# A change to a kernel

A Trainium2 kernel in Tile. Each change is traced through the code before it is run; then its result is given, and at the end why.

## The inputs

From the reference program:

~~~python
D_MODEL = 1024
BATCH = 1
SEQ = 256
DEPTH = 1
CHUNK = 64
Q_BLOCK = 128
EPS = 1e-6
FOX_HEADS = 4
FOX_DIM = 128
GDN_HEADS = 4
GDN_DK = 128
GDN_DV = 128
GDN_CONV = 4
SB_HEADS = 4
SB_DIM = 128
MEM_TOKENS = 256
MEM_HEADS = 4
MEM_DIM = 128
D_FF = 2816
FFN_CONV = 3
N_BRANCH = 3
FOX_W = FOX_HEADS * FOX_DIM
GDN_KW = GDN_HEADS * GDN_DK
GDN_VW = GDN_HEADS * GDN_DV
SB_W = SB_HEADS * SB_DIM
MEM_W = MEM_HEADS * MEM_DIM
IN_SPLITS = (
    FOX_W, FOX_W, FOX_W, FOX_HEADS,
    GDN_KW, GDN_KW, GDN_VW, GDN_HEADS, GDN_HEADS, GDN_VW,
    SB_W, SB_W, SB_W,
    N_BRANCH * D_MODEL,
)
N_IN = sum(IN_SPLITS)
D_MIX = D_MODEL
N_ATTN_HEADS = 8
ATTN_HEAD_DIM = 64
D_ATTN = N_ATTN_HEADS * ATTN_HEAD_DIM
D_POOL = D_MIX - D_ATTN
POOL_WINDOWS = (2, 4, 8, 16)
N_POOL_GROUPS = len(POOL_WINDOWS)
POOL_GROUP_DIM = D_POOL // N_POOL_GROUPS
D_IN = 3 * D_ATTN + D_POOL
MOBA_BLOCK = 256
MOBA_TOPK = 3
Q_CHUNK = 32
N_MEM = 256
XA_HEADS = 4
XA_HEAD_DIM = D_MODEL // XA_HEADS
def setup_inputs(seed=0):
    out = dict(first_inputs(seed))
    for name, value in second_inputs(seed + 1).items():
        if name != "x":
            out[name + "_2"] = value
    return out
def setup_inputs(seed=0):
    import zlib
    import numpy as np
    out = dict(_drawn_inputs(seed))
    spreads = {}
    factors = {'norm_mix': 3.277,
     'fox_qnorm': 8.0,
     'fox_knorm': 8.0,
     'gdn_onorm': 6.936,
     'gate_bias': 8.0,
     'norm_xq': 8.0,
     'norm_mem': 8.0,
     'mq_norm': 8.0,
     'mk_norm': 8.0,
     'norm_ffn': 12.602,
     'ffn_conv_b': 24.774,
     'ffn1_pre_g_2': 64.0,
     'ffn1_post_g_2': 64.0,
     'mix_pre_g_2': 48.081,
     'pool_scale_2': 56.432,
     'mix_post_g_2': 54.945,
     'xa_pre_g_2': 8.0,
     'mem_g_2': 6.633,
     'xa_post_g_2': 63.22,
     'ffn2_pre_g_2': 64.0,
     'ffn2_post_g_2': 64.0}
    for name, (base, spread) in spreads.items():
        noise = np.random.default_rng([zlib.crc32(name.encode()), seed]).standard_normal(out[name].shape)
        drawn = base * np.exp(spread * noise) if base else spread * noise
        out[name] = __import__('jax').numpy.asarray(drawn.astype(out[name].dtype))
    for name, factor in factors.items():
        out[name] = (out[name] * factor).astype(out[name].dtype)
    return out
~~~

## The kernel

This version passes the check below. Parts that the changes do not touch are left out, as marked.

~~~python
import numpy as np
import concourse.bass as bass
import concourse.tile as tile
from concourse import mybir
F32 = mybir.dt.float32
F32R = mybir.dt.float32r
AF = mybir.ActivationFunctionType
ALU = mybir.AluOpType
AX = mybir.AxisListType
PSUM = bass.MemoryType.PSUM
P = 128
T = 256
D = 1024
DFF = 2816
NFF = DFF // P
# ... lines 16 to 33 left out
LIMIT = {"s2": 6, "pat": 5, "s1": 3, "row": 4}
SLACK = 0.15
LN_EXP = "natural_log_exp_and_others"
# ... lines 37 to 39 left out
        out[name] = (n, w)
        n += w
    return out, n
VEC, NVEC = columns((
    ("eps1", 1), ("eps128", 1), ("eps4", 1), ("sgn", 1), ("rowbias", 1), ("alog", 1), ("norm_mix", 8),
    ("ones", P),
# ... lines 46 to 52 stand in the diff
))
NVEC0 = VEC["ones"][0]
CON, NCON = columns((
    ("ident", P), ("rst", T), ("m1l", P), ("u1", P), ("uinc", P),
    ("y2", 64), ("y4", 64), ("y8", 64), ("y16", 64), ("y32", 64),
    ("negtri", P), ("negones", P), ("sb01", P), ("sbneg", 384),
    ("foxm", 384), ("alibi", 384), ("cnt", 4 * 16),
))
def const_tables():
    c = np.zeros((P, NCON), np.float32)
    def put(name, a):
        o, w = CON[name]
        c[:, o:o + w] = np.asarray(a, np.float32).reshape(P, w)
    i = np.arange(P)
    r, q = i[:, None], i[None, :]
    put("ident", r == q)
    rst = np.zeros((P, T))
    rst[0:4] = 1
    rst[64:68] = (np.arange(T) % 64 != 0)[None]
# ... lines 72 to 79 left out
    put("negones", -np.ones((P, P)))
    put("sb01", r < q)
    strict = np.where(r < q, 0.0, NEG)
    put("sbneg", np.concatenate([strict, np.zeros((P, P)), strict], 1))
    inc = np.where(q <= r, 0.0, NEG)
    put("foxm", np.concatenate([inc, np.zeros((P, P)), inc], 1))
    rel0 = np.where(q <= r, q - r, NEG)
    put("alibi", np.concatenate([rel0, (q - r) - P, rel0], 1))
    t = np.arange(16)
    put("cnt", np.broadcast_to(np.stack([1.0 / np.minimum(t + 1, w) for w in (2, 4, 8, 16)])
                               .astype(np.float32)[None], (P, 4, 16)))
    return c
class Pace:
# ... lines 93 to 110 left out
    def cells(ap):
        row = ap.ap[0][0]
        lo = ap.offset % row if row else 0
        hi = lo + sum(s * (n - 1) for s, n in list(ap.ap)[1:])
        return ap.tensor.name, lo // 64, hi // 64
    def ready(self, *aps):
        t = 0.0
        for ap in aps:
            n, a, b = self.cells(ap)
            d = self.due.get(n, {})
            t = max([t] + [d.get(i, 0.0) for i in range(a, b + 1)])
        return t
    def issue(self, eng, op, args, kwargs):
        aps = [a for a in list(args) + list(kwargs.values()) if hasattr(a, "tensor")]
        if eng == "dma":
            out = args[0]
            n = 1
            for _, w in list(out.ap):
# ... lines 129 to 132 left out
        else:
            size = lambda a: int(np.prod([w for _, w in list(a.ap)[1:]]))
            n = max(size(a) for a in aps) if aps else 0
            cols = sum(1 for a in aps[1:] if size(a) == 1 and n > 1)
            start = max(self.free[eng], self.ready(*aps[1:]) + self.HOP if len(aps) > 1 else 0.0)
# ... lines 138 to 152 left out
            if aps:
# ... lines 154 to 161 left out
        if kwargs.get("accum_out") is not None:
            outs.append(kwargs["accum_out"])
# ... lines 164 to 168 left out
        for a in aps:
# ... lines 170 to 187 left out
    def tile(self, key, bufs, t):
        ring = self.rings.setdefault(key, [])
        if len(ring) >= bufs and key[1] in ("wh", "wl", "raw", "pmm", "sq", "rb"):
            self.base[t.tensor.name] = self.used.get(ring[-bufs], 0.0) + self.HOP
        ring.append(t.tensor.name)
        return t
class Tiles:
    def __init__(self, pace, pool, bufs):
        self.pace, self.pool, self.bufs = pace, pool, bufs
    def tile(self, shape, dt, tag=None, bufs=None, name=None):
        kw = {k: v for k, v in (("tag", tag), ("bufs", bufs)) if v is not None}
        return self.pace.tile((id(self), tag or name), bufs or self.bufs, self.pool.tile(shape, dt, name=name, **kw))
# ... lines 200 to 211 left out
class Act:
    def __init__(self, K, nk, tag):
        n4 = (nk + 3) // 4
        self.his = [K.a4(F32R, tag) for _ in range(n4)]
        self.los = [K.a4(F32R, tag) for _ in range(n4)]
# ... lines 217 to 224 left out
class Job:
    def __init__(self, loads, ncols, act, done, kind="a", ready=None, rev=False, kper=None):
# ... lines 227 to 229 left out
        self.kind = kind
        self.ready = ready
        self.name = loads[0]
        self.ps = None
# ... lines 234 to 236 left out
        for name, c, nk in loads:
            kb = 0
            while kb < nk:
                ka, kb = kb, min(nk, kb + (kper.pop(0) if kper else 1024 // ncols))
                self.pieces.append({"src": (name, c, ka * ncols, kb * ncols), "k": (k0 + ka, k0 + kb), "job": self})
            k0 += nk
        if rev:
# ... lines 244 to 248 left out
class Stream:
    def __init__(self, K):
        self.K = K
# ... lines 252 to 254 left out
        self.ld = self.sp = 0
        self.loading = self.busy = False
        self.pcs = []
    def spawn(self, gen):
        th = Thread(gen)
        self.threads.append(th)
        self.advance(th)
        return th
# ... lines 263 to 272 left out
        while any(t in self.threads for t in ths):
# ... lines 274 to 301 left out
        self.pcs = []
# ... lines 303 to 319 left out
    def start_of(self, pc):
        job = pc["job"]
        act = job.act.v
        ks = range(*pc["k"])
        if act is None or not all(k in act.has_hi for k in ks):
            return None
        if job not in self.begun:
# ... lines 327 to 352 left out
    def products(self, pc):
        K, job = self.K, pc["job"]
# ... lines 355 to 397 left out
class Kern:
# ... lines 399 to 404 left out
        self.live = {k: [0.0] * m for k, m in LIMIT.items()}
    def nm(self, s):
        self.n += 1
        return f"{s}_{self.n}"
    def V(self, name, j=0):
        o, _ = VEC[name]
# ... lines 411 to 414 left out
    def C(self, name):
        o, w = CON[name]
        return self.con[:, o:o + w]
    def a4(self, dt=F32, tag="a4"):
        bufs = {"a4": 12, "g": 12, "sg": 2}[tag]
        return self.p["a"].tile([P, 4, T], dt, tag=tag, bufs=bufs, name=self.nm(tag))
    def g4(self):
        return self.a4(F32, "g")
    def room(self, **n):
        for k, m in n.items():
            while True:
                t = sorted(self.live[k])
                if len(t) >= m and t[m - 1] <= self.nc.now + SLACK:
                    break
                yield t[m - 1] if len(t) >= m else None
    def drop(self, **n):
        for k, m in n.items():
            self.live[k] += [self.nc.last + self.nc.HOP] * m
# ... lines 433 to 443 left out
    def tiny(self, w):
        return self.p["tiny"].tile([P, w], F32, tag=f"tiny{w}", name=self.nm("tiny"))
    def pmm(self):
        return self.p["pmm"].tile([P, 2, T], F32, tag="pmm", name=self.nm("pmm"))
    def pat(self):
        t = self.take("pat")
        return self.nc.begin(self.p["pat"].tile([P, 512], F32, tag="pat", name=self.nm("pat")), t)
    def mm(self, out, lhsT, rhs, start, stop):
        return self.nc.tensor.matmul(out, lhsT, rhs, start=start, stop=stop, skip_group_check=True)
    def tt(self, out, a, b, op, eng=None):
        (eng or self.nc.vector).tensor_tensor(out, a, b, op=op)
    def table(self, name):
        self.nc.scalar.preload_act_table_set(name)
    def load_weight(self, pc):
        name, c, a, b = pc["src"]
        raw = self.p["raw"].tile([P, 1024], F32, tag="raw", name=self.nm("raw"))
        pc["raw"] = raw[:, :b - a]
        self.nc.sync.dma_start(pc["raw"], self.w[name][c][:, a:b])
    def split_weight(self, pc):
        _, _, a, b = pc["src"]
# ... lines 464 to 467 left out
        self.nc.vector.tensor_tensor(lo, pc["raw"], hi.bitcast(F32), op=ALU.subtract)
        pc["hl"] = hi, lo
    def new_act(self, nk, tag="a4"):
        return Act(self, nk, tag)
# ... lines 472 to 490 left out
        q = self.p["sq"].tile([P, 2, T], F32, tag="sq", name=self.nm("sq"))
# ... lines 492 to 502 left out
    def sq_rows(self, st, box, eps="eps1", scale=1.0 / D, urgent=False, col=False):
        nc = self.nc
        while st["adds"] or not (urgent or "last" in st):
            yield
        yield nc.ready(st["acc"] if urgent else st["last"])
        yield from self.room(s1=1)
        one = self.s1()
        if urgent:
            nc.gpsimd.tensor_tensor(one, st["acc"][:, 0, :], st["acc"][:, 1, :], op=ALU.add)
            while "last" not in st:
                yield
            parts = [one, st["last"][:, 0, :], st["last"][:, 1, :]]
        else:
            nc.gpsimd.tensor_tensor(st["acc"], st["acc"], st["last"], op=ALU.add)
            nc.gpsimd.tensor_tensor(one, st["acc"][:, 0, :], st["acc"][:, 1, :], op=ALU.add)
            parts = [one]
            yield
        yield from self.room(pat=1)
        ps = self.pat()
        for i, a in enumerate(parts):
            if i == 1:
                yield nc.ready(a)
            self.mm(ps[:, :T], self.ones(), a, i == 0, i == len(parts) - 1)
        w = T
        if col:
            for t in range(2):
                for i, a in enumerate(parts):
                    self.mm(ps[:, T + t:T + t + 1], a[:, t * P:t * P + P], self.ones()[:, 0:1],
                            i == 0, i == len(parts) - 1)
            w = T + 2
        self.drop(s1=1)
        yield
        rb = self.p["rb"].tile([P, T + 2], F32, tag="rb", name=self.nm("rb"))
        nc.scalar.activation(rb[:, :w], ps[:, :w], AF.Ln, scale=scale, bias=self.V(eps))
        nc.scalar.activation(rb[:, :w], rb[:, :w], AF.Exp, scale=-0.5)
        self.drop(pat=1)
        box.v = rb
    def headnorm(self, src, dst, g, scale, eps, a=0, b=4):
        nc = self.nc
        js = [slice(i, i + 2) for i in range(a, b, 2)]
        yield from self.room(s2=len(js))
# ... lines 544 to 563 left out
    def rb2(self, rb, n=2):
        return rb[:, None, 0:T].to_broadcast([P, n, T])
    def softmax_pv(self, src, kind, causal, scale, vs, outs):
# ... lines 567 to 578 left out
        yield from self.room(s2=1)
        pr = self.s2().rearrange("p a b -> p (a b)")
        sm = self.tiny(2)
        for qb, o, w in segs:
            nc.scalar.activation(pr[:, o:o + w], src[:, o:o + w], AF.Exp, bias=mx[:, qb:qb + 1],
                                 scale=scale, accum_out=sm[:, qb:qb + 1])
# ... lines 585 to 590 left out
        yield from self.room(pat=1)
        pt = self.pat()
# ... lines 593 to 595 left out
                nc.tensor.transpose(pt[:, d:d + P], pr[:, o + kb * P:o + kb * P + P], self.C("ident"))
        self.drop(s2=1)
        yield
        yield from self.room(s2=1)
# ... lines 600 to 605 left out
        self.drop(pat=1)
        yield
        yield from self.room(pat=1)
# ... lines 609 to 614 left out
        self.drop(s2=1)
# ... lines 616 to 620 left out
        self.drop(pat=1)
def fox_head(K, h, q, k, v, crow, y):
    nc = K.nc
    yield from K.room(pat=1)
    ps = K.pat()
# ... lines 626 to 630 left out
    yield from K.room(s2=1)
    t = K.s2().rearrange("p a b -> p (a b)")[:, :384]
    nc.vector.scalar_tensor_tensor(t, ps[:, :384], P ** -0.5, K.C("foxm"), op0=ALU.mult, op1=ALU.add)
    K.drop(pat=1)
# ... lines 635 to 643 left out
    yield from K.room(pat=1)
    ps = K.pat()
# ... lines 646 to 649 left out
    yield from K.room(s2=2)
    e, sp = flat(K.s2()), flat(K.s2())
    nc.scalar.activation(e, z, AF.Abs)
    nc.scalar.activation(e, e, AF.Exp, scale=-1.0)
    nc.scalar.activation(e, e, AF.Ln, bias=1.0)
# ... lines 655 to 661 left out
    K.drop(s2=2)
    yield
    yield from K.room(s2=1)
    a = flat(K.s2())
    K.tt(a, z, K.C("sbneg"), ALU.add)
    K.drop(pat=1)
# ... lines 668 to 670 left out
    yield from K.room(pat=1)
# ... lines 672 to 674 left out
    K.drop(s2=1)
# ... lines 676 to 678 left out
    yield from K.room(pat=1)
    ps = K.pat()
# ... lines 681 to 692 left out
    yield from K.room(pat=1)
    ps = K.pat()
# ... lines 695 to 697 left out
    yield from K.room(s2=1)
    t = K.s2().rearrange("p a b -> p (a b)")[:, :384]
    nc.vector.scalar_tensor_tensor(t, K.C("alibi"), 2.0 ** -(hh + 1), ps[:, :384], op0=ALU.mult, op1=ALU.add)
    K.drop(pat=1)
# ... lines 702 to 708 left out
    yield from K.room(pat=1)
    ps = K.pat()
# ... lines 711 to 724 left out
    K.drop(pat=1)
class Gdn:
    def __init__(self, K):
        self.K = K
        self.gated = False
    def rows(self, ps, rb):
        K, nc = self.K, self.K.nc
# ... lines 732 to 745 left out
        K.drop(row=1)
        nc.vector.tensor_scalar(v[R], v[R], m[R], None, op0=ALU.mult)
        nc.vector.tensor_tensor_scan(c[R], K.C("rst")[R], v[R], 0.0, ALU.mult, ALU.add)
        K.drop(row=1)
# ... lines 750 to 752 left out
        G = slice(64, 68)
# ... lines 754 to 761 left out
    def gates(self):
        K, nc = self.K, self.K.nc
        c, tl, v8 = self.c, self.tl, self.v8
        ident = K.C("ident")
        yield from K.room(pat=1)
# ... lines 767 to 771 left out
        K.drop(row=1)
        yield
        cols = K.p["tiny"].tile([P, 4, 4, 2], F32, tag="cols", bufs=1, name=K.nm("cols"))
        pcv = pc.rearrange("p (a t m) -> p a m t", a=2, t=2)
        lb, gc, be, tail = (cols[:, i] for i in range(4))
# ... lines 777 to 779 left out
        K.drop(pat=1)
        nc.vector.tensor_tensor(be, lb, gc, op=ALU.add)
        yield
        ecol = K.p["tiny"].tile([P, 4, 4, 2], F32, tag="ecol", bufs=1, name=K.nm("ecol"))
# ... lines 784 to 786 left out
        yield from K.room(pat=1)
# ... lines 788 to 793 left out
        self.egl = K.p["tiny"].tile([P, 4, 4], F32, tag="egl", bufs=1, name=K.nm("egl"))
        nc.scalar.activation(self.egl, pg[:, :16].rearrange("p (h n) -> p h n", h=4), AF.Exp)
        K.drop(pat=1)
# ... lines 797 to 822 left out
        K.drop(row=1)
# ... lines 824 to 833 left out
        K, nc = self.K, self.K.nc
# ... lines 835 to 843 left out
    def main(self, q, k, v, done):
        K, nc, v8 = self.K, self.K.nc, self.v8
        ident = K.C("ident")
# ... lines 847 to 851 left out
        def tokens(src, t):
            yield nc.ready(src)
            yield from K.room(pat=1)
            pt = K.pat()
# ... lines 856 to 859 left out
            cb = lambda col: col[:, :, t:t + 1].to_broadcast([P, 4, P])
# ... lines 861 to 863 left out
            else:
                nc.vector.tensor_tensor(vb4[:, :, t, :], p4, cb(self.eb), op=ALU.mult)
            K.drop(pat=1)
# ... lines 867 to 869 left out
        sides = [K.st.spawn(tokens(*x)) for x in ((k, 0), (k, 1), (v, 0), (v, 1))]
        LT, M, MT, attn = self.Eb, self.Em, self.Eu, self.Ec
        for j in range(2):
            for rhs, outs in ((k, (M, MT, LT)), (q, (attn,))):
                yield nc.ready(rhs)
                yield from K.room(pat=1)
# ... lines 876 to 883 left out
                K.drop(pat=1)
        idb = ident[:, None, :].to_broadcast([P, 8, P])
# ... lines 886 to 891 left out
        def turned(m8, mt8, s):
            odd = lambda a: a.rearrange("p i (b two s) -> p (i b) two s", two=2, s=s)[:, :, 1, :]
            pts = []
            for j in range(2):
                yield from K.room(pat=1)
                pts.append(K.pat())
                for i in range(4):
                    nc.tensor.transpose(pts[j][:, i * P:i * P + P], m8[:, 4 * j + i, :], ident)
            yield
            for j in range(2):
                nc.scalar.activation(odd(mt8[:, 4 * j:4 * j + 4, :]),
                                     odd(pts[j].rearrange("p (i m) -> p i m", i=4)), AF.Copy)
                K.drop(pat=1)
        lt8, m8, mt8 = v8(LT), v8(M), v8(MT)
        for s in (2, 4, 8, 16, 32):
            halves = lambda a: a.rearrange("p i (b two s) -> p i b two s", two=2, s=s)
            flat = lambda a: a.rearrange("p i b s -> p (i b) s")
            Y = K.g4()
            y8 = v8(Y)
            nc.gpsimd.memset(flat(halves(y8)[:, :, :, 1, :]), 0.0)
            yield from K.room(pat=1)
# ... lines 913 to 916 left out
            if s > 2:
                side = K.st.spawn(turned(m8, mt8, s // 2))
            yield nc.ready(py)
            msk = K.C(f"y{s}").rearrange("p (b s) -> p b s", s=s)
            msk = msk[:, None].to_broadcast([P, 8, 64 // s, s])
            nc.vector.tensor_tensor(halves(y8)[:, :, :, 0, :], py.rearrange("p (i b s) -> p i b s", i=8, s=s), msk,
                                    op=ALU.mult)
            K.drop(pat=1)
            yield
            pv = lambda a: a.rearrange("p (i s) -> p i s", s=s)
            while side in K.st.threads:
                yield
            yield nc.ready(y8, mt8)
            yield from K.room(pat=1)
# ... lines 931 to 943 left out
            K.drop(pat=1)
            yield
        while any(t in K.st.threads for t in sides):
            yield
        U, WT = K.g4(), K.g4()
        vb8, kb8 = v8(vb), v8(kbe)
        for j in range(2):
            yield nc.ready(vb, kbe, MT)
            yield from K.room(pat=2)
# ... lines 953 to 957 left out
            nc.scalar.activation(f2(U, j), pu, AF.Copy)
            nc.vector.tensor_copy(f2(WT, j), pw)
            K.drop(pat=2)
        yield nc.ready(U, WT)
        done.add("inverse")
        O = K.g4()
        vn = K.g4().rearrange("p h (t m) -> p h t m", t=2)
        U4 = U.rearrange("p h (t m) -> p h t m", t=2)
        S = None
        for n in range(4):
# ... lines 968 to 971 left out
            if S is not None:
                vnew = vn[:, :, t, :]
                yield from K.room(pat=1)
# ... lines 975 to 977 left out
                if n < 3:
                    yield from K.room(s2=1)
                    Sn = K.s2().rearrange("p a b -> p (a b)")
                    g4 = self.egl[:, :, n:n + 1].to_broadcast([P, 4, P])
                    nc.gpsimd.tensor_tensor(Sn.rearrange("p (h m) -> p h m", h=4),
                                            S.rearrange("p (h m) -> p h m", h=4), g4, op=ALU.mult)
# ... lines 984 to 986 left out
                K.drop(pat=1)
                yield nc.ready(vn[ps, :, t, :])
            if n < 3:
                yield from K.room(pat=1)
# ... lines 991 to 993 left out
            yield from K.room(pat=1)
# ... lines 995 to 1000 left out
            if n < 3:
                yield nc.ready(pS)
                if S is None:
                    yield from K.room(s2=1)
                    Sn = K.s2().rearrange("p a b -> p (a b)")
                    nc.vector.tensor_copy(Sn, pS)
                else:
                    nc.vector.tensor_tensor(Sn, Sn, pS, op=ALU.add)
                    K.drop(s2=1)
                K.drop(pat=1)
                S = Sn
            yield nc.ready(po)
            nc.scalar.activation(O[:, :, cs], po[:, :256].rearrange("p (h m) -> p h m", h=4), AF.Copy)
            K.drop(pat=1)
# ... lines 1015 to 1017 left out
        K.drop(s2=1)
# ... lines 1019 to 1021 left out
def model(K, aps):
    nc = K.nc
    p = K.p
    st = K.st = Stream(K)
# ... lines 1026 to 1029 left out
    def job(loads, ncols, act, cb, **kw):
        jobs.append(Job(loads, ncols, act, cb, **kw))
# ... lines 1032 to 1035 left out
    held = set()
    def free_half(j, box):
        return lambda: None if j in held or box.v is None else nc.ready(box.v)
    def wait(*names):
        while not all(n in done for n in names):
            yield
    def group(name, n, cb):
        left = [n]
        def f(ps, j):
            cb(ps, j)
            done.add(f"{name}.{j}")
            left[0] -= 1
            if left[0] == 0:
                done.add(name)
# ... lines 1050 to 1053 left out
    def fm(w, c0, n, act, rb, dst, name, scale=None, **kw):
        def put(ps, j):
            if scale is None:
                K.tt(dst(2 * j), ps[0], K.rb2(rb.v), ALU.mult)
            else:
                for i in range(2):
                    nc.vector.scalar_tensor_tensor(dst(2 * j)[:, i, :], ps[0][:, i, :], scale, rb.v[:, 0:T],
                                                   op0=ALU.mult, op1=ALU.mult)
        g = group(name, n, put)
        def one(j, **kw):
            job([(w, c0 + j, 8)], 256, act, lambda ps: g(ps, j), ready=known(rb), **kw)
        return one
    def tm(w, c0, n, act, rb, dst, name, **kw):
        def put(ps, j):
            for t in range(2):
                nc.scalar.activation(dst(j)[:, t, :], ps[0][:, t, :], AF.Copy, scale=rb.v[:, T + t:T + t + 1])
        g = group(name, n, put)
        def one(j):
            job([(w, c0 + j, 8)], 256, act, lambda ps: g(ps, j), kind="b", ready=known(rb), **kw)
        return one
    class Lazy:
        def __init__(self, make):
            self.make, self.t = make, None
        def __call__(self):
            if self.t is None:
                self.t = self.make()
            return self.t
    def pair_of(*lz):
# ... lines 1082 to 1087 stand in the diff
        def part(q, m):
            if nact.v is None:
                nact.v = K.new_act(8)
            xs = x[:, m:m + 2, :]
            K.tt(xs, xs, q, ALU.add)
            yield
            for e in range(2):
                K.split_hi(nact.v, m + e, x[:, m + e, :], K.V(gain, m + e))
            yield
            for e in range(2):
                K.split_lo(nact.v, m + e, x[:, m + e, :], K.V(gain, m + e))
            yield from K.sq_add(sq, xs)
        def cb(ps, j):
            if not begun:
                begun.append(j)
                K.table(LN_EXP)
                st.spawn(K.sq_rows(sq, rb, col=col))
            st.spawn(part(ps[0], 2 * j))
        for j in range(n):
            job(loads_of(j), 256, act, lambda ps, j=j: cb(ps, j))
# ... lines 1108 to 1114 stand in the diff
        xs = lambda n: x[:, 2 * n:2 * n + 2, :]
# ... lines 1116 to 1124 stand in the diff
            def finish(n):
                for i in range(2):
                    K.split_hi(a, 2 * n + i, x[:, 2 * n + i, :], K.V(next_gain, 2 * n + i))
                yield
# ... lines 1129 to 1150 stand in the diff
                fm, xm = fs(0)[:, m, :], x[:, m, :]
                K.tt(fm, fm, r.v[:, 0:T], ALU.mult)
                K.tt(xm, xm, fm, ALU.add)
            yield nc.ready(x[:, 0, :])
            st.spawn(finish(0))
            scaled(1)
            for n in range(1, 4):
                added(n)
                yield nc.ready(xs(n))
                st.spawn(finish(n))
        def part(q, n):
            for i in range(2):
                m = 2 * n + i
                nc.scalar.activation(f[m // 4]()[:, m % 4, :], q[:, i, :], AF.Copy, scale=K.V(post_g, m))
            yield from K.sq_add(sq, q)
        def cb(ps, n):
            if left[0] == 4:
                K.table(LN_EXP)
                st.spawn(K.sq_rows(sq, r, "eps4" if half else "eps1", (4.0 if half else 1.0) / D, urgent=True))
            if left[0] == 1:
                st.spawn(K.sq_add(sq, ps[0]))
                for i in range(2):
                    m = 2 * n + i
                    nc.scalar.activation(f[m // 4]()[:, m % 4, :], ps[0][:, i, :], AF.Copy, scale=K.V(post_g, m))
                st.spawn(chain())
            else:
                st.spawn(part(ps[0], n))
            left[0] -= 1
        for n in range(4):
            job(loads_of(n), 256, act, lambda ps, n=n: cb(ps, n), rev=rev)
# ... lines 1181 to 1186 stand in the diff
    K.table(LN_EXP)
    xact.v = K.new_act(8)
    def start(j):
        yield nc.ready(x[:, 2 * j, :])
        for i in range(2):
            K.split_hi(xact.v, 2 * j + i, x[:, 2 * j + i, :], K.V("norm_mix", 2 * j + i))
# ... lines 1193 to 1196 left out
    G = Gdn(K)
    gq, gk, gv = (Lazy(K.g4) for _ in range(3))
    def gdn_in(ps, i, j):
        held.add(j)
        K.tt(K.ypad[:, 2 * j:2 * j + 2, 4:260], ps[0], K.rb2(xrb.v), ALU.mult)
        def th():
            yield
            yield from G.conv(K.ypad, j, 16 * i, (gq, gk, gv)[i]())
            held.discard(j)
            if i == 2 and j == 1:
                K.table("silu_and_others")
                for lz in (gk, gq, gv, gz):
                    for b in range(2):
                        nc.scalar.activation(lz()[:, 2 * b:2 * b + 2, :], lz()[:, 2 * b:2 * b + 2, :], AF.Silu)
                K.table(LN_EXP)
                done.add("silu")
                st.spawn(mark(G.main(gq(), gk(), gv(), done), "gdn"))
        st.spawn(th())
    def small_in(ps):
        def th():
            yield from G.rows(ps[0], xrb.v)
            yield from G.gates()
        st.spawn(th())
    sq_, sk_, sv_ = (Lazy(K.a4) for _ in range(3))
    yc, ya, yb = Box(), Box(), Box()
    def make(box, n, tag="a4"):
# ... lines 1223 to 1230 stand in the diff
    gz = Lazy(K.g4)
    jz = fm("w_in", 6, 2, xact, xrb, pair_of(gz), "gz")
    def jg(i, j):
        job([("w_in", 2 * i + j, 8)], 256, xact, lambda ps: gdn_in(ps, i, j), ready=free_half(j, xrb))
    jq(0, kper=KP0)
    job([("w_small", 0, 8)], 128, xact, small_in, ready=known(xrb))
# ... lines 1237 to 1249 left out
    def stick_pair(j):
        yield from wait(f"sv.{j}", "silu")
        y = make(yc, 4)
        for h in (2 * j, 2 * j + 1):
            yield from turn(stick_head(K, h, sq_(), sk_(), tok(sv_), y))
            done.add(f"stick{h}")
    heads = [0]
    def turn(gen):
        while heads[0] >= HEADS:
# ... lines 1259 to 1263 left out
    def gates(b):
        sg = [Lazy(lambda: K.a4(tag="sg")) for _ in range(2)]
        sgb[b] = sg
        left = [4]
        dst = pair_of(*sg)
        def cb(ps, j):
            K.tt(dst(2 * j), ps[0], K.rb2(xrb.v), ALU.mult)
            left[0] -= 1
            if left[0] == 2:
                done.add(f"raw{b}0")
            if left[0] == 0:
                done.add(f"raw{b}")
                done.add(f"raw{b}1")
        for j in range(4):
            job([("w_in", 20 + 4 * b + j, 8)], 256, xact, lambda ps, j=j: cb(ps, j), ready=known(xrb))
    def sigmoids(b, parts, *after):
        for ms in parts:
            yield from wait(f"raw{b}{ms[-1] // 4}", *after)
            sg = sgb[b]
            yield nc.ready(*(sg[m // 4]()[:, m % 4, :] for m in ms))
            K.table("sigmoid_and_others")
            for m in ms:
                s = sg[m // 4]()[:, m % 4, :]
                nc.scalar.activation(s, s, AF.Sigmoid, bias=K.V("gate_bias", 8 * b + m))
            K.table(LN_EXP)
            done.update(f"gate{b}{m // 4}" for m in ms)
    mixed = [Lazy(K.a4) for _ in range(2)]
    mact = Box()
    def mix(w, y, b, first, last):
        dm = pair_of(*mixed)
        left = [4]
        def part(q, n):
            if last and mact.v is None:
                mact.v = K.new_act(8)
            dg, d = sgb[b][n // 4]()[:, n % 4:n % 4 + 2, :], dm(n)
            if first:
                K.tt(d, q, dg, ALU.mult)
            else:
                K.tt(dg, q, dg, ALU.mult)
                if not last:
                    yield
                K.tt(d, d, dg, ALU.add, None if last else nc.gpsimd)
# ... lines 1306 to 1315 left out
        for c in range(4):
            job([(w, c, 4)], 256, y, lambda ps, c=c: st.spawn(part(ps[0], 2 * c)),
                ready=lambda c=c: nc.ready(sgb[b][c // 2]()) if f"gate{b}{c // 2}" in done else None)
    gates(2)
    fq, fk, fv = (Lazy(K.a4) for _ in range(3))
    jq = fm("w_in", 14, 2, xact, xrb, pair_of(fq), "fq")
    jk = fm("w_in", 16, 2, xact, xrb, pair_of(fk), "fk")
    jv = tm("w_in", 18, 2, xact, xrb, tm_of(fv), "fv")
# ... lines 1324 to 1332 left out
    def fox_pair(j):
        yield from wait(f"fq.{j}", f"fk.{j}")
        yield nc.ready(fq()[:, 2 * j:2 * j + 2, :], fk()[:, 2 * j:2 * j + 2, :])
        yield from st.join(*(K.headnorm(t(), t(), K.V(g), 1.0 / P, "eps1", 2 * j, 2 * j + 2)
                             for t, g in ((fq, "fox_qnorm"), (fk, "fox_knorm"))))
        yield from wait(f"fv.{j}")
        y = make(ya, 4)
        for h in (2 * j, 2 * j + 1):
            yield from turn(fox_head(K, h, fq(), fk(), tok(fv), G.cf, y))
            done.add(f"fox{h}")
    def yb_out():
        yield from wait("gdn")
        O = G.O
        yb.v = K.new_act(4, "g")
        yield nc.ready(O, gz())
        for h in range(0, 4, 2):
            K.tt(O[:, h:h + 2, :], O[:, h:h + 2, :], gz()[:, h:h + 2, :], ALU.mult)
# ... lines 1350 to 1356 left out
    def load_mem(name, gain, tag):
        act, rb = Box(), Box()
        def th():
            a = act.v = K.new_act(8, tag)
            s = K.sq_begin()
            st.spawn(K.sq_rows(s, rb, col=True))
            for j in range(4):
                yield from K.room(s2=1)
                src = K.s2()
                nc.sync.dma_start(src, aps[name][:, 2 * j:2 * j + 2, :])
# ... lines 1367 to 1373 left out
                K.drop(s2=1)
        return act, rb, th
    m1act, m1rb, m1load = load_mem("memT", "norm_mem", "g")
    m2act, m2rb, m2load = load_mem("memT_2", "mem_g_2", "a4")
    mk, mq, mv = Lazy(K.g4), Lazy(K.a4), Lazy(K.a4)
    def mem_k(n0, n, **kw):
        fm("w_mkv", n0, n, m1act, m1rb, lambda t: mk()[:, 2 * n0 + t:2 * n0 + t + 2, :], f"mk{n0}", **kw)(0)
    xk = [Lazy(K.a4) for _ in range(2)]
    xv = [Lazy(K.a4) for _ in range(2)]
    def xa_kv(c):
# ... lines 1384 to 1386 left out
        else:
            d = tm_of(xv[(c - 4) // 2])
# ... lines 1389 to 1392 left out
    act, rb = residual(lambda j: [("w_out", j, 8)], 4, mact, "norm_xq", weave_n=3)
    xa_kv(0)
    jq = fm("w_mq", 0, 2, act, rb, pair_of(mq), "mq")
    jv = tm("w_mkv", 2, 2, m1act, m1rb, tm_of(mv), "mv")
# ... lines 1397 to 1401 left out
    def mem_pair(j):
# ... lines 1403 to 1407 left out
        def head(h):
            yield from turn(mem_head(K, h, mq(), mk(), tok(mv), y))
            done.add(f"mem{h}")
        yield nc.ready(mq()[:, 2 * j:2 * j + 2, :], mk())
        for h in (2 * j, 2 * j + 1):
            st.spawn(head(h))
# ... lines 1414 to 1419 left out
    act, rb = residual(lambda j: [("w_mo", j, 4)], 4, ym, "norm_ffn")
    def ffn(w, act, rb, unit, name):
        h = Box()
        def cb(ps, j):
            if h.v is None:
                K.table("silu_and_others")
                h.v = K.new_act(NFF, "g")
            st.spawn(mark(unit(ps[0], j, h.v, rb.v), f"{name}{j}"))
        for j in range(NFF):
            job([(w, j, 8)], 256, act, lambda ps, j=j: cb(ps, j), ready=free_half(j % 2, rb),
# ... lines 1430 to 1433 left out
    def conv_unit(ps, j, h, r):
        yp = K.ypad[:, 2 * (j % 2):2 * (j % 2) + 2, :]
        held.add(j % 2)
        K.tt(yp[:, :, 4:260], ps, K.rb2(r), ALU.mult)
        yield
        yield from K.room(s2=1)
        u = K.s2()
        w = lambda i, k: K.V("ffn_conv", (i * NFF + j) * 3 + k)
        for i in range(2):
            nc.scalar.activation(u[:, i, :], yp[:, i, 4:260], AF.Identity, scale=w(i, 2),
                                 bias=K.V("ffn_conv_b", i * NFF + j))
# ... lines 1445 to 1452 left out
    def swiglu_unit(ps, j, h, r):
        u = K.s2()
        K.tt(u, ps, K.rb2(r), ALU.mult)
        yield
        yield from gate_unit(u, j, h)
    def gate_unit(u, j, h):
# ... lines 1459 to 1465 left out
        K.drop(s2=1)
    h = ffn("w_up", act, rb, conv_unit, "up")
    act, rb = residual(down_loads("w_down"), 4, h, "ffn1_pre_g_2")
    h = ffn("ffn1_w_up_2", act, rb, swiglu_unit, "up1")
    act, rb = post(down_loads("ffn1_w_down_2"), h, "ffn1_post_g_2", True, "mix_pre_g_2", col=True)
    xa_kv(5)
    xa_kv(6)
    q2, k2, v2 = (Lazy(K.g4) for _ in range(3))
    yact = Box()
    jq = fm("w_in_2", 0, 2, act, rb, pair_of(q2), "q2", scale=0.125)
    jk = fm("w_in_2", 2, 2, act, rb, pair_of(k2), "k2")
    jv = tm("w_in_2", 4, 2, act, rb, tm_of(v2), "v2")
    pool_left = [4]
    def moba(hh, po, ended):
# ... lines 1480 to 1483 left out
        yield from turn(moba_head(K, hh, q2(), k2(), tok(v2), po, ended))
# ... lines 1485 to 1487 left out
    def pool_unit(p0, g, r):
        w = 2 << g
        eng = nc.vector if g > 1 else nc.gpsimd
        yield from K.room(row=2, s1=1)
        a, b = K.s1("row"), K.s1("row")
        for t in (a, b):
            nc.gpsimd.memset(t[:, 0:16], 0.0)
        K.tt(a[:, 16:], p0, r[:, 0:T], ALU.mult)
        yield
        pin = K.s1()
        nc.scalar.activation(pin, a[:, 16:], AF.Copy)
        yield nc.ready(a)
        d = 1
        while d < w:
# ... lines 1502 to 1505 left out
        cnt = K.C("cnt").rearrange("p (g t) -> p g t", g=4)[:, g, :]
# ... lines 1507 to 1510 left out
        yield from K.room(pat=1)
# ... lines 1512 to 1515 left out
        nc.scalar.activation(y, pp[:, :T], AF.Copy, scale=K.V("pool_scale_2", g))
        K.drop(pat=1)
# ... lines 1518 to 1521 left out
        K.drop(row=2, s1=1)
# ... lines 1523 to 1525 left out
    def jp(j, act2=act, rb=rb, kper=None):
        def cb(ps, j):
            for i in range(2):
                st.spawn(pool_unit(ps[0][:, i, :], 2 * j + i, rb.v))
        job([("w_in_2", 6 + j, 8)], 256, act2, lambda ps: cb(ps, j), ready=known(rb), kper=kper)
    for i, c in enumerate(MOBA_ORDER.split()):
        {"q": jq, "k": jk, "v": jv, "p": jp, "x": xa_kv}[c[0]](int(c[1]), **({"kper": KP3} if i < 3 else {}))
        if c == MOBA_ORDER.split()[2]:
            weave(3)
# ... lines 1535 to 1541 stand in the diff
        jq(j, kper=KP2 if j < 3 else None)
        if j == 2:
            weave(3)
    def xa(hh):
        yield from wait(f"xq.{hh}")
        y = make(yx, 8, "g")
        tq = lambda m: xq[m // 4]()[:, m % 4, :]
        tk = lambda m: xk[m // 4]()[:, m % 4, :]
        tv = lambda hh: tok(xv[hh // 2])[:, :, 256 * (hh % 2):256 * (hh % 2) + 256]
# ... lines 1551 to 1559 stand in the diff
    pos = [[] for _ in range(4)]
    ends = [[] for _ in range(4)]
    st.threads += [Thread(g) for g in (
        stick_pair(0), stick_pair(1), sigmoids(2, S2, "stick0", "stick1", "stick2", "stick3"),
        fox_pair(0), fox_pair(1), sigmoids(0, S0, "fox0", "fox1", "fox2", "fox3"), yb_out(), sigmoids(1, S1),
        after([M1_AFTER], m1load), after(["raw1"], m2load), mark(mk_norm(), "mkn"), mem_pair(0), mem_pair(1),
        *(moba(hh, pos[hh // 2], ends[hh // 2]) for hh in range(8)), *(xa(hh) for hh in range(4)),
# ... lines 1567 to 1570 left out
    ps = K.pat()
    for i in range(WARM):
        K.mm(ps[:, :T], warm[:, 0:P], warm, True, True)
    K.drop(s1=1, pat=1)
    for j in range(4):
        nc.sync.dma_start(x[:, 2 * j:2 * j + 2, :], aps["xT"][:, 2 * j:2 * j + 2, :])
        if j < 3:
            st.load_to(j + 1)
        if j == 0:
            nc.sync.dma_start(K.vec0, aps["vec"][:, 0:NVEC0])
    nc.sync.dma_start(K.vec, aps["vec"][:, NVEC0:])
    def constants():
        half = CON["negtri"][0]
        for n, dst, src in ((5, K.con[:, 0:half], aps["con"][:, 0:half]), (9, K.con[:, half:], aps["con"][:, half:]),
                            (40, K.poolw, aps["pool_w"])):
            while st.ld < n:
                yield
            nc.sync.dma_start(dst, src)
    st.spawn(constants())
    for j in range(4):
        st.spawn(start(j))
    st.spawn(K.sq_rows(xsq, xrb, col=True))
    st.run()
def build(tc, aps):
    from contextlib import ExitStack
    nc = tc.nc
    with ExitStack() as es:
        pool = lambda name, bufs, **kw: es.enter_context(tc.tile_pool(name=name, bufs=bufs, **kw))
        bufs = {"x": 1, "c": 1, "a": 12, "s2": 6, "s1": 3, "tiny": 8, "sq": 4, "rb": 4, "wh": 4, "wl": 4, "raw": 3,
                "pmm": 3, "pat": 5}
        pools = {n: (pool(n, b, **({"space": PSUM} if n in ("pmm", "pat") else {})), b) for n, b in bufs.items()}
        K = Kern(tc, pools, aps)
        c = K.p["c"]
        K.vec0 = c.tile([P, NVEC0], F32, name="vec0")
        K.vec = c.tile([P, NVEC - NVEC0], F32, name="vec")
        K.con = c.tile([P, NCON], F32, name="con")
        K.poolw = c.tile([P, 4, P], F32, name="poolw")
        K.ypad = c.tile([P, 4, 260], F32, name="ypad")
        with tc.manual_schedule():
            nc.gpsimd.memset(K.ypad[:, :, 0:4], 0.0)
            model(K, aps)
            if PRINT: print('EST', K.nc.free)
def pack(w, tiles, ncols, ksplit=None):
    kt = w.shape[0] // P
    w4 = w.reshape(kt, P, w.shape[1] // P, P)[:, :, tiles]
    npc = ncols // P
    nch = len(tiles) // npc
    w5 = w4.reshape(kt, P, nch, npc, P)
    out = np.ascontiguousarray(w5.transpose(2, 1, 0, 3, 4)).reshape(nch, P, kt * ncols)
    if ksplit is None:
        return out
    res = np.zeros((nch * len(ksplit), P, 2048), np.float32)
# ... lines 1623 to 1628 left out
def layout(inp):
    a = {k: np.asarray(v) for k, v in inp.items()}
    out = {}
    def fm(v):
        return np.ascontiguousarray(v[0].T.reshape(8, P, T).transpose(1, 0, 2))
    out["xT"], out["memT"], out["memT_2"] = fm(a["x"]), fm(a["mem"]), fm(a["mem_2"])
    vec = np.zeros((P, NVEC), np.float32)
# ... lines 1636 to 1642 left out
    s = np.ones((P, 1), np.float32)
    s[0:4] = -1
    s[32:36] = -1
    put("sgn", s)
    o = VEC["rowbias"][0]
    vec[0:4, o] = a["fox_fbias"][0]
    vec[64:68, o] = a["gdn_dt_bias"][0]
# ... lines 1650 to 1656 stand in the diff
    put("gdn_conv", a["gdn_conv"][0].reshape(4, 12, P).transpose(2, 1, 0).reshape(P, -1))
    out["vec"] = vec
    out["con"] = const_tables()
    w = a["w_in"][0]
    offs = np.cumsum([0, 512, 512, 512, 4, 512, 512, 512, 4, 4, 512, 512, 512, 512, 3072])
    seg = lambda i: w[:, offs[i]:offs[i + 1]]
    small = np.zeros((D, P), np.float32)
    small[:, 0:4], small[:, 32:36], small[:, 64:68] = seg(3), seg(7), seg(8)
    out["w_small"] = pack(small, [0], 128)
    big = np.concatenate([seg(i) for i in (4, 5, 6, 9, 10, 11, 12, 0, 1, 2, 13)], axis=1)
    out["w_in"] = pack(big, list(range(big.shape[1] // P)), 256)
    for name in ("w_oa", "w_ob", "w_oc", "w_mo"):
        out[name] = pack(a[name][0], list(range(8)), 256)
    for name in ("w_out", "w_mq", "w_mkv", "w_in_2", "w_out_2", "xa_wq_2", "xa_wkv_2", "xa_wo_2"):
        out[name] = pack(a[name][0], list(range(a[name].shape[2] // P)), 256)
    inter = [t for j in range(NFF) for t in (j, NFF + j)]
    out["w_up"] = pack(a["w_up"][0], inter, 256)
    for f in ("ffn1", "ffn2"):
# ... lines 1675 to 1680 stand in the diff
    import concourse.bacc as bacc
    from concourse.bass_utils import run_bass_kernel_spmd
    arrays = layout(inputs)
    nc = bacc.Bacc("TRN2", target_bir_lowering=False, num_devices=1)
    aps = {}
    for name, a in arrays.items():
        aps[name] = nc.dram_tensor(name, a.shape, mybir.dt.from_np(a.dtype), kind="ExternalInput").ap()
    aps["out"] = nc.dram_tensor("out_0_dram", (P, 8, T), F32, kind="ExternalOutput").ap()
    with tile.TileContext(nc) as tc:
# ... lines 1690 to 1693 stand in the diff
~~~

## The check

Each version is built for the chip and then run in the instruction-level simulator with its race detector on. The run must end, and the outputs must be finite and agree with the reference within bounds. A version can fail by a data race, a semaphore race, a deadlock, NaN or inf, wrong values, a read of memory that it has not written, or a refusal by the build. The simulator fills memory that was never written with NaN and refuses most reads of bytes that still belong to an earlier tile. Tile gives a tile its slot at its first write; tiles of one tag take their slots in the order in which the code first writes them, while other ready work may be reordered; a deadlock over slots is found when the kernel is built.

## Change 1, to the kernel above

~~~diff
--- before.py
+++ after.py
@@ -46,7 +46,6 @@
     ("norm_xq", 8), ("norm_mem", 8), ("norm_ffn", 8),
     ("ffn1_pre_g_2", 8), ("ffn1_post_g_2", 8), ("mix_pre_g_2", 8), ("mix_post_g_2", 8),
     ("xa_pre_g_2", 8), ("mem_g_2", 8), ("xa_post_g_2", 8), ("ffn2_pre_g_2", 8),
-    ("ffn2_post_g_2", 8),
     ("gate_bias", 24), ("ffn_conv", 3 * 2 * NFF), ("ffn_conv_b", 2 * NFF), ("gdn_conv", 48),
     ("fox_qnorm", 1), ("fox_knorm", 1), ("mq_norm", 1), ("mk_norm", 1), ("gdn_onorm", 1),
     ("pool_scale_2", 4),
@@ -1082,6 +1081,8 @@
         return lambda n: lz[n // 4]()[:, n % 4:n % 4 + 2, :]
     def tm_of(lz):
         return lambda j: lz().rearrange("p (t a) b -> p t (a b)", t=2)[:, :, 256 * j:256 * j + 256]
+    def tok(lz):
+        return lz().rearrange("p (t a) b -> p t (a b)", t=2)
     def residual(loads_of, n, act, gain, col=False, weave_n=0):
         nact, rb, sq = Box(), Box(), K.sq_begin()
         begun = []
@@ -1108,7 +1109,7 @@
             if j + 1 == weave_n:
                 weave(weave_n)
         return nact, rb
-    def post(loads_of, act, post_g, half, next_gain, col=False, rev=False, weave_n=0):
+    def post(loads_of, act, post_g, half, next_gain, col=False, rev=False, weave_n=0, then=None):
         nact, rb, r, sq = Box(), Box(), Box(), K.sq_begin()
         f = [Lazy(lambda: K.a4(tag="sg")) for _ in range(2)]
         fs = lambda n: f[n // 2]()[:, 2 * (n % 2):2 * (n % 2) + 2, :]
@@ -1116,9 +1117,8 @@
         left = [4]
         def chain():
             sq2 = K.sq_begin()
-            if next_gain:
-                a = nact.v = K.new_act(8)
-                st.spawn(K.sq_rows(sq2, rb, col=col))
+            a = nact.v = K.new_act(8)
+            st.spawn(K.sq_rows(sq2, rb, col=col))
             while r.v is None:
                 yield
             yield nc.ready(r.v)
@@ -1129,22 +1129,12 @@
                 for i in range(2):
                     K.split_lo(a, 2 * n + i, x[:, 2 * n + i, :], K.V(next_gain, 2 * n + i))
                 yield from K.sq_add(sq2, xs(n))
+                if then:
+                    yield from then(n)
             def scaled(n, eng=None):
                 K.tt(fs(n), fs(n), K.rb2(r.v), ALU.mult, eng)
             def added(n, eng=None):
                 K.tt(xs(n), xs(n), fs(n), ALU.add, eng)
-            def result(n):
-                yield nc.ready(xs(n))
-                nc.sync.dma_start(aps["out"][:, 2 * n:2 * n + 2, :], xs(n))
-            if not next_gain:
-                scaled(3, nc.gpsimd)
-                added(3, nc.gpsimd)
-                st.spawn(result(3))
-                for n in range(3):
-                    scaled(n)
-                    added(n)
-                    st.spawn(result(n))
-                return
             for n in (2, 3):
                 scaled(n, nc.gpsimd)
             for m in range(2):
@@ -1181,6 +1171,62 @@
             if n + 1 == weave_n:
                 weave(weave_n)
         return nact, rb
+    def turn_x(xt):
+        def f(n):
+            yield nc.ready(x[:, 2 * n:2 * n + 2, :])
+            yield from K.room(pat=1)
+            pt = K.pat()
+            for t in range(2):
+                for i in range(2):
+                    nc.tensor.transpose(pt[:, t * T + i * P:t * T + i * P + P], x[:, 2 * n + i, t * P:t * P + P],
+                                        K.C("ident"))
+            yield
+            nc.scalar.activation(tm_of(xt[n // 2])(n % 2), pt.rearrange("p (t c) -> p t c", t=2), AF.Copy)
+            K.drop(pat=1)
+        return f
+    def result(loads_of, act, row, xt):
+        f = [Lazy(lambda: K.a4(tag="sg")) for _ in range(2)]
+        G = Lazy(K.a4)
+        st12 = K.p["tiny"].tile([P, 12], F32, tag="sums", bufs=1, name="sums")
+        sums, r = st12[:, 0:8], st12[:, 8:12]
+        out = aps["out"].rearrange("p (t a) b -> p t (a b)", t=2)
+        def load_row():
+            while st.ld < len(st.pcs) - 30:
+                yield
+            nc.sync.dma_start(G().rearrange("p a b -> p (a b)"), aps[row].to_broadcast([P, D]))
+        def square(q, n, t):
+            junk = K.p["sq"].tile([P, 2, T], F32, tag="sq", name=K.nm("sq"))
+            nc.scalar.activation(junk[:, 0, :], q[:, t, :], AF.Square, accum_out=sums[:, 4 * t + n:4 * t + n + 1])
+        def gained(q, n):
+            g = G().rearrange("p a b -> p (a b)")[:, None, T * n:T * n + T].to_broadcast([P, 2, T])
+            K.tt(tm_of(f[n // 2])(n % 2), q, g, ALU.mult)
+        def cb(q, n):
+            if n == 0:
+                K.table(LN_EXP)
+            if n < 3:
+                for t in range(2):
+                    square(q, n, t)
+                gained(q, n)
+                return
+            for t in range(2):
+                s = sums[:, 4 * t:4 * t + 3]
+                nc.vector.tensor_reduce(r[:, t:t + 1], s, AX.X, ALU.add)
+                nc.vector.tensor_scalar(r[:, t:t + 1], r[:, t:t + 1], 4.0 / D, 4e-6, op0=ALU.mult, op1=ALU.add)
+            for t in range(2):
+                square(q, n, t)
+                rt = r[:, 2 + t:3 + t]
+                nc.scalar.activation(rt, sums[:, 4 * t + n:4 * t + n + 1], AF.Ln, scale=4.0 / D, bias=r[:, t:t + 1])
+                nc.scalar.activation(rt, rt, AF.Exp, scale=-0.5)
+            gained(q, n)
+            for t in range(2):
+                for j in range(2):
+                    o = tok(f[j])[:, t, :]
+                    nc.vector.scalar_tensor_tensor(o, o, r[:, 2 + t:3 + t], tok(xt[j])[:, t, :],
+                                                   op0=ALU.mult, op1=ALU.add)
+                    nc.sync.dma_start(out[:, t, 512 * j:512 * j + 512], o)
+        for n in range(4):
+            job(loads_of(n), 256, act, lambda ps, n=n: cb(ps[0], n), kind="b")
+        st.spawn(load_row())
     def down_loads(w):
         return lambda n: [(w, 3 * n + i, nk) for i, nk in enumerate((8, 8, 6))]
     xact, xrb, xsq = Box(), Box(), K.sq_begin()
@@ -1223,8 +1269,6 @@
         if box.v is None:
             box.v = K.new_act(n, tag)
         return box.v
-    def tok(lz):
-        return lz().rearrange("p (t a) b -> p t (a b)", t=2)
     jq = fm("w_in", 8, 2, xact, xrb, pair_of(sq_), "sq", scale=P ** -0.5)
     jk = fm("w_in", 10, 2, xact, xrb, pair_of(sk_), "sk")
     jv = tm("w_in", 12, 2, xact, xrb, tm_of(sv_), "sv")
@@ -1535,7 +1579,7 @@
     act, rb = post(lambda n: [("w_out_2", n, 8)], yact, "mix_post_g_2", False, "xa_pre_g_2", rev=True, weave_n=3)
     xa_kv(4)
     xa_kv(7)
-    xq = [Lazy(K.g4) for _ in range(2)]
+    xq, xt = [Lazy(K.g4) for _ in range(2)], [Lazy(K.a4) for _ in range(2)]
     yx = Box()
     jq = fm("xa_wq_2", 0, 4, act, rb, pair_of(*xq), "xq")
     for j in range(4):
@@ -1551,9 +1595,10 @@
         yield nc.ready(tq(2 * hh), tq(2 * hh + 1))
         yield from turn(xa_head(K, hh, tq, tk, tv, y))
         done.add(f"xa.{hh}")
-    act, rb = post(lambda n: [("xa_wo_2", n, 8)], yx, "xa_post_g_2", False, "ffn2_pre_g_2", weave_n=3)
+    act, rb = post(lambda n: [("xa_wo_2", n, 8)], yx, "xa_post_g_2", False, "ffn2_pre_g_2", weave_n=3,
+                   then=turn_x(xt))
     h = ffn("ffn2_w_up_2", act, rb, swiglu_unit, "up2")
-    post(down_loads("ffn2_w_down_2"), h, "ffn2_post_g_2", True, None)
+    result(down_loads("ffn2_w_down_2"), h, "post_row", xt)
     def after(names, gen):
         yield from wait(*names)
         yield from gen()
@@ -1650,7 +1695,7 @@
     vec[64:68, VEC["alog"][0]] = a["gdn_a_log"][0]
     for name in ("norm_mix", "norm_xq", "norm_mem", "norm_ffn", "ffn1_pre_g_2", "ffn1_post_g_2",
                  "mix_pre_g_2", "mix_post_g_2", "xa_pre_g_2", "mem_g_2", "xa_post_g_2", "ffn2_pre_g_2",
-                 "ffn2_post_g_2", "gate_bias", "ffn_conv_b", "pool_scale_2", "fox_qnorm", "fox_knorm",
+                 "gate_bias", "ffn_conv_b", "pool_scale_2", "fox_qnorm", "fox_knorm",
                  "mq_norm", "mk_norm", "gdn_onorm"):
         put(name, a[name][0].reshape(-1, P).T)
     put("ffn_conv", a["ffn_conv"][0].reshape(3, 2 * NFF, P).transpose(2, 1, 0).reshape(P, -1))
@@ -1675,6 +1720,7 @@
         out[f"{f}_w_up_2"] = pack(np.concatenate([a[f"{f}_w_gate_2"][0], a[f"{f}_w_up_2"][0]], axis=1), inter, 256)
     for name in ("w_down", "ffn1_w_down_2", "ffn2_w_down_2"):
         out[name] = pack(a[name][0], list(range(8)), 256, (8, 8, 6))
+    out["post_row"] = np.ascontiguousarray(a["ffn2_post_g_2"])
     out["pool_w"] = np.ascontiguousarray(a["pool_w_2"][0].transpose(1, 0, 2))
     return out
 def kernel(**inputs):
@@ -1690,4 +1736,4 @@
         build(tc, aps)
     r = run_bass_kernel_spmd(nc, [arrays], core_ids=[0])
     o = r.results[0]["out_0_dram"]
-    return np.ascontiguousarray(o.transpose(1, 0, 2).reshape(D, T).T)[None]
+    return np.ascontiguousarray(o.reshape(P, 2, D).transpose(1, 0, 2)).reshape(1, T, D)
~~~

### Trace

1. Hunks in order.
- `VEC` loses `("ffn2_post_g_2", 8)`; later offsets shift by name.
- `tok` moves up; its body is unchanged.
- `post` gains `then=` and loses its `if not next_gain` and `result` branch.
- New `turn_x`: one `pat` bank per call, 4 transposes, an ACT copy to an `xt` tile (tag `a4`).
- New `result`: two `sg` tiles, one `a4` tile `G`, one tiny tile `sums` [P,12], junk from tag `sq`, four `kind="b"` jobs, a spawned `load_row`, four output DMAs.
- `xt` is two lazy `a4` tiles.
- The xa `post` passes `then=turn_x(xt)`, and the last stage calls `result`.
- Host: `post_row` is added and the output is reshaped token-major.

2. `VEC`. Is the removed name still read? The only use was `post(..., "ffn2_post_g_2", True, None)`, which is gone. `V(name)` goes through the table, and `put` no longer names it. `ones` precedes the removed entry, so `NVEC0` is unchanged. Closed.

3. `post` without the `None` branch. The three remaining calls all pass a gain string, so `K.V(next_gain, ...)` is always legal. Closed.

4. `turn_x` values. For n=1, t=1, i=0, the source is `x[:, 2, 128:256]` and the destination is `pt[:, 256:384]`. The copy writes `tm_of(xt[0])(1)`, which is columns 256:512 of both token halves. Feature block 2 starts at feature 256, which matches. For n=3 the target is `xt[1]`, columns 256:512, features 768 to 1023. The bank holds 512 fp32 (2 KiB). The Trainium skill's PSUM page says `first_mm` clears bits, not data, so the four packed transposes keep their data. `x` is final after `added(n)` and is not written again. `room(pat=1)` pairs with `drop(pat=1)`. Closed.

5. `result` arithmetic. `sums[:, 4t+n]` holds the square sum of 256 features. For n=0..2 the columns are 0,1,2 and 4,5,6; the reduce takes `4t:4t+3`. Then r = (4/D)·s + 4e-6, and the last Ln adds (4/D)·sum3 with that bias. Exp with -0.5 gives 1/sqrt(4·ms + 4e-6), which is half of the usual factor with eps 1e-6. Columns 3 and 7 are written by `square(q, 3, t)` before the Ln reads them. No column is read unwritten.

6. Layout. `gained(q, n)` writes [P,2,256] into `f[n//2]` from `q` in PSUM and `G` in SBUF, so only one operand is in PSUM. `tok(f[j])[:, t, :]` is 512 features from 512j, and `out[:, t, 512*j:...]` matches. The host reads `o.reshape(P, 2, D)` with token t·128+p. `tok(xt[j])` has the same order. Closed.

7. `kind="b"` with 22 k-tiles. The three loads advance `k0` by 8, 8, 6. Existing `b` jobs already span two pieces. The start flags of the two token halves in one bank are in `products`, which is left out; nothing can be said beyond that.

8. `sg` tag, 2 slots. The `f` tiles of the xa `post` are last read by `added` before the down projection begins. The new pair is first written at job 0 of the down projection. Closed.

9. `load_row`: when does its DMA issue? Its guard is `while st.ld < len(st.pcs) - 30: yield`. `result` runs while `model` registers jobs, and its last line is `st.spawn(load_row())`. `spawn` does `self.threads.append(th)` and `self.advance(th)`, so the generator starts at once. At that time `Stream.__init__` has set `self.ld = self.sp = 0` and `self.pcs = []`. `job` does `jobs.append(Job(...))`: it adds to the list `jobs`, not to `st.pcs`. A second `self.pcs = []` stands in a later method of `Stream`, whose text is left out; it appears to be where pieces are gathered. `weave(3)` still works on registered jobs in between, so gathering would follow registration. With an empty list the guard is 0 < -30, false. The DMA to `G()` is then the first `a4` write of the kernel, ahead even of `x`.

10. What does an early `G` cost? Its last reader is `gained(q, 3)`, nearly the last instruction. One of the 12 `a4` slots is held from start to end, leaving 11. The other long-lived threads are added through `st.threads += [...]`, after registration; only this one is spawned early.

11. Does the `a4` demand reach 12? An `Act` of 8 takes 2+2 = 4 tiles, one of 4 takes 2.
- Start of the mixer: `xact` 4, `sq_`, `sk_`, `sv_` 3, `yc` 2, then `fq`, `fk`, `fv` 3: 12. `xact` is read by later gate jobs. `stick_pair` waits for "silu", and only the four jobs of `gates(2)` separate it from the `fq` jobs.
- At `w_out`: `mact` 4 (read by all four jobs), the `norm_xq` act 4 (written from job 0 on), `m2act` 4 (kept until `xa_kv(7)`): 12.
- At the mix `post`: `m2act` 4, `xk` 2, `xv` 2, new act 4: 12.
Three places use the whole tag. With `G` resident each wants 13.

12. Would a 13th tile merely wait? Take `w_out`. The last tile of the new act is first written by `split_lo` after job 2's part, and needs a slot of `mact`, which PE releases only in job 3. Job 3 also needs its weight pieces, whose `lo` comes from `nc.vector.tensor_tensor(lo, pc["raw"], ...)`. The program is emitted under `tc.manual_schedule()`, so an act write placed ahead of a needed split or head instruction on one queue blocks it. The Trainium skill's page on PSUM states that VectorE queues are strict FIFO. The same holds for `fv` or `fk` ahead of a stick head's DVE work. `room` and `LIMIT` do not cover `a4`, so nothing in the emission delays such a write. That is a cycle over slots.

13. `xt` itself. Its two tiles appear after the xa heads, when `xk`, `xv` and the old act are finished. The live set is then the new act 4, `xt` 2 and `G` 1. Closed.

14. `square` junk. Tag `sq` has 4 slots, and junk is written by ACT and never read, so slots free quickly. Closed.

15. Weighing. Values, layout and PSUM use hold up. The fault is the guard evaluated on an empty `pcs`, which pins an `a4` slot throughout a kernel whose `a4` peaks already equal 12. It depends on the left-out place where `pcs` is filled, though the order of `job` and `weave` points to after registration. The forecast is a slot deadlock found at build, with a pass as the alternative if the pieces exist earlier or the waits resolve.

Verdict before the run: it deadlocks (chance of passing: 35 in 100).

### Result

The version deadlocked.

~~~text
DeadlockException: Deadlock detected!
Tile raw_1274_9389 (needed by I-9390, InstDMACopy from kernel.py::206) is waiting for a slot of tag 'raw' of pool 'raw' (bufs=3); all of that tag's slots are held by raw_1258_9251, raw_1262_9268, raw_1268_9343.
Tile a4_1271_9382 (needed by I-9383, InstActivation from kernel.py::206) is waiting for a slot of tag 'a4' of pool 'a' (bufs=12); all of that tag's slots are held by a4_1250_9222, a4_1251_9223, a4_1252_9224, a4_1253_9225, a4_1263_9304, a4_480_3312, a4_481_3313, a4_482_3314, a4_483_3315, a4_579_4000, a4_5_109, a4_658_4493.
If the tiles on a line above must be live at the same time, raise bufs= for their tag or give some of them another tag.
  line 1735, in kernel: with tile.TileContext(nc) as tc:
~~~

## Trying a fix

Steps 9 to 11: the guard on an empty `st.pcs` fires `load_row` at once. `a4_5_109` is likely `G`; with `a4_480` to `a4_483` (likely `m2act`), an act in `a4_1250` to `a4_1253` and three `xk`/`xv` tiles it fills all 12, so `a4_1271` waits.

~~~diff
--- before.py
+++ after.py
@@ -1192,4 +1192,5 @@
         out = aps["out"].rearrange("p (t a) b -> p t (a b)", t=2)
         def load_row():
+            yield from wait(*(f"xa.{hh}" for hh in range(4)))
             while st.ld < len(st.pcs) - 30:
                 yield
~~~

`G` is now first written after all four xa heads, when `m2act`, `xk` and `xv` have had their last reads. From there an act of 4, `xt` 2 and `G` 1 make 7 of 12. The down projection comes 22 up jobs later, so `G` should be written before `gained`. The old guard stays and should then see filled `pcs`. The remaining risk is a value or race fault in `result`, hidden until now. Chance of passing: 86 in 100.

The patched version passed the check.

The pass bears out that the early write of `G` was the fault, since the patch delays nothing else; the patched version was not run on a chip. Which tiles the other holders are is inferred from their names, because lines that make them are left out. The patch cures the fault and gives up no part of the change. By the printed piece sizes the retained guard likely still opens later than the wait ends, so the wait likely matters only in that it carries the guard past the filling of `pcs`. No other printed place needs mending.

## Why change 1 failed

The deciding rule, printed in the message, is that a tag has only its `bufs` slots, and the build stops when a tile needs one and none can be released. Before the change nothing in tag `a4` lived from the start to the last stage: the old `result` branch wrote `x` out and kept its `f` tiles in tag `sg`, so a peak of 12 still fitted. With `G` written at the start and last read in `gained(q, 3)`, only 11 slots were left for that peak.

On a chip. The build stops while the instructions are being ordered, so no program exists and nothing reaches a chip.

The trace in hindsight. Step 9 decided it: the guard is evaluated on an empty `pcs`, and the message's early `a4` holder agrees. Step 10's slot held from the start agrees with it too.

Step 11 goes too far in "Three places use the whole tag. With `G` resident each wants 13": by the names, the build went past the mixer and `w_out` and stopped at name 1271. At those two places either fewer tiles were needed at once or the thirteenth could wait, and the message does not tell which. Its sum for the mix `post`, 4 + 2 + 2 + 4 = 12, matches the demand in kind, but that demand likely arises already after the ffn1 `post`, at `xa_kv(5)` and `xa_kv(6)`.

Step 12 is false in "That is a cycle over slots", said of `w_out`. Its sentence "The same holds for `fv` or `fk` ahead of a stick head's DVE work" is false as well, since the build went past the mixer. The writes that the message names are an `InstActivation` on `a4` and an `InstDMACopy` on `raw`. A split queued behind such a write would not be named, so the message does not settle step 12's account of how one blocked queue holds up the rest.

Steps 9 and 12 leaned on left-out `Stream` lines. The early holder and the pass of the patched version, which only delays `load_row`, support step 9's reading.

To carry over. When a change spawns a thread during job registration to delay a load, evaluate its guard with the counters as they stand at the spawn, empty list included. Then add the tile it would hold to each peak of its tag, up to its last reader. A sum above `bufs` is a deadlock only where no holder can be released before the waiting write; otherwise the write waits.
